# A change to a kernel

A Trainium2 kernel in raw Bass. Each change is traced through the code before it is run; then its result is given, and at the end why.

## The inputs

From the reference program:

~~~python
D_MODEL = 1024
BATCH = 1
SEQ = 256
DEPTH = 1
N_MIXERS = 2
EPS = 1e-5
CONV_WIDTH = 31
CONF_INNER = D_MODEL
SSM_EXPAND = 2
D_INNER = SSM_EXPAND * D_MODEL
SSM_HEAD_DIM = 64
SSM_HEADS = D_INNER // SSM_HEAD_DIM
SSM_GROUPS = 8
SSM_STATE = 128
SSM_CONV = 4
SSD_CHUNK = 128
SSM_CONV_DIM = D_INNER + 2 * SSM_GROUPS * SSM_STATE
SSM_IN_WIDTH = 2 * D_INNER + 2 * SSM_GROUPS * SSM_STATE + SSM_HEADS
N_EXPERTS = 32
TOP_K = 4
D_FF = D_MODEL
SWIGLU_LIMIT = 7.0
SWIGLU_ALPHA = 1.702
MOE_BLOCK = 256
kernel_name = 'hybrid_conformer_mamba2_moe_adaln'
~~~

The reference program's inputs, by name, type and shape:

~~~text
x: float32 [1, 256, 1024]
c: float32 [1, 1024]
ada_w: float32 [1, 1024, 6144]
ada_b: float32 [1, 6144]
mix_norm_g: float32 [1, 1024]
ffn_norm_g: float32 [1, 1024]
conf_pw1_w: float32 [1, 1024, 2048]
conf_pw1_b: float32 [1, 2048]
conf_dw_w: float32 [1, 31, 1024]
conf_dw_b: float32 [1, 1024]
conf_ln_g: float32 [1, 1024]
conf_ln_b: float32 [1, 1024]
conf_pw2_w: float32 [1, 1024, 1024]
conf_pw2_b: float32 [1, 1024]
ssm_in_w: float32 [0, 1024, 6176]
ssm_conv_w: float32 [0, 4, 4096]
ssm_conv_b: float32 [0, 4096]
ssm_dt_bias: float32 [0, 32]
ssm_a_log: float32 [0, 32]
ssm_d: float32 [0, 32]
ssm_norm_g: float32 [0, 2048]
ssm_out_w: float32 [0, 2048, 1024]
router_w: float32 [1, 1024, 32]
router_b: float32 [1, 32]
exp_w1: float32 [1, 32, 1024, 2048]
exp_b1: float32 [1, 32, 2048]
exp_w2: float32 [1, 32, 1024, 1024]
exp_b2: float32 [1, 32, 1024]
final_norm_g: float32 [1024]
~~~

## The kernel

This version passes the check below. Parts that the changes do not touch are left out, as marked.

~~~python
from contextlib import ExitStack
import concourse.bass as bass
from concourse import mybir
F32 = mybir.dt.float32
BF16 = mybir.dt.bfloat16
I32 = mybir.dt.int32
U32 = mybir.dt.uint32
ALU = mybir.AluOpType
ACT = mybir.ActivationFunctionType
AX = mybir.AxisListType
P = 128
EPS = 1e-5
# ... lines 13 to 19 stand in the diff
SHIFTS = 4
BLK = 32
def build_trunk(nc, x, c, ada_w, ada_b, mix_g, ffn_g, pw1_w, pw1_b, dw_w, dw_b, ln_g, ln_b,
                pw2_w, pw2_b, router_w, router_b, exp_w1, exp_b1, exp_w2, exp_b2, final_g, out):
    T, D = x.shape[1], x.shape[2]
    E = router_w.shape[2]
    F = exp_w2.shape[2]
    TAPS = dw_w.shape[1]
    PAD = TAPS - 1
    KT = D // P
    TT = T // P
    H = F // 2
    EXTRA = 8
    NCH = 12
# ... lines 34 to 40 left out
    CH_EXP = len(stream)
    assert E == 32 and T == 2 * WIDE and D == 1024 and NCH == RING and CH_EXP % RING == 0
    ctx = ExitStack()
    with ctx:
        def sb(name, shape, dt=F32):
            return ctx.enter_context(nc.sbuf_tensor(name, shape, dt))
        def sem(name):
            return ctx.enter_context(nc.semaphore(name))
# ... lines 49 to 53 left out
        NB = P // BLK
# ... lines 55 to 69 left out
        onehot = sb("onehot", [P, 2, TT, P])
# ... lines 71 to 76 left out
        xg = sb("xg", [P, 2, KT, WIDE])
# ... lines 78 to 80 left out
        actT = sb("actT", [P, 8, P])
# ... lines 82 to 93 left out
        b1s = sb("b1s", [3 * E, 2 * F], BF16)
        b1f = sb("b1f", [E, 2 * F])[:, :]
        b2f = sb("b2f", [P, H])
        g2half = sb("g2half", [P, H])
        g2full = sb("g2full", [P, D])
        rw = sb("rw", [P, KT, E])
        rb = sb("rb", [E, 1])
        ident = sb("ident", [P, P])
        mean_of = sb("mean_of", [P, P])
# ... lines 103 to 110 stand in the diff
        logit = sb("logit", [P, TT, E])
        top = sb("top", [P, TT, 8])
        topi = sb("topi", [P, TT, 8], U32)
# ... lines 114 to 119 left out
        hits, gates4 = (flat[:, at:at + TT * TOP_K * E].rearrange("p (t k e) -> p t k e", t=TT, k=TOP_K)
                        for at in (D, D + TT * TOP_K * E))
        mask = sb("mask", [P, TT, E])
        mask_bf = sb("mask_bf", [P, TT, E], BF16)
        most = sb("most", [P, 1])
# ... lines 125 to 133 stand in the diff
        fin = sb("fin", [P, TT])
# ... lines 135 to 140 stand in the diff
        S_PS = [bank[6:8], bank[4:6]]
        s_x, s_vec, s_dw, s_b1 = sem("x_in"), sem("vec_in"), sem("dw_in"), sem("b1_in")
        s_rw, s_g2b, s_fng, s_out = sem("rw_in"), sem("late_in"), sem("fng_in"), sem("out_done")
        landed = [sem(f"landed{n}") for n in range(RING)]
        used = sem("chunks_used")
        s_const, s_const_v = sem("const_ready"), sem("const_v_ready")
        p_vec, p_dw, p_x, v_vec, v_dw = sem("vec_turned"), sem("dw_turned"), sem("x_turned"), sem("vcol_ready"), sem("dwcol_ready")
        v_xa, v_xv, s_sq, p_st, s_root, s_rstd = (sem(n) for n in
            ("xT_by_act", "xT_by_dve", "squares_ready", "stat_ready", "root_ready", "rstd_ready"))
        s_cact, s_cwide, s_b1f, s_acc_free = sem("cact_ready"), sem("cwide_ready"), sem("b1_split"), sem("acc_free")
        s_row, p_row, s_mod, s_h = sem("modrow_ready"), sem("modrow_turned"), sem("mod_ready"), sem("h_ready")
        s_glu, s_u, s_sv, s_sa, s_tapw, p_taps, s_pad = (sem(n) for n in
            ("glu_ready", "u_ready", "u_shifted_by_dve", "u_shifted_by_act", "tap_weights_ready", "pe_taps_done", "pads_zeroed"))
        s_conv, s_csq, s_stat, s_m2, s_var = (sem(n) for n in
            ("conv_ready", "conv_squared", "sums_ready", "mean_squared", "variance_ready"))
        s_cent, s_silu, s_eye = sem("centred"), sem("silu_ready"), sem("eye_ready")
        s_nrm = sem("ln_normed")
        p_pw2, s_y2, s_x2, s_n2, s_h2 = sem("pw2_done"), sem("y_scaled"), sem("x2_ready"), sem("x2_normed"), sem("h2_ready")
        p_log, s_logT, p_log2, s_logit = sem("logitsT_done"), sem("logT_ready"), sem("logits_done"), sem("logit_ready")
        p_h2, s_hi, s_rest, s_mid, s_lo = sem("h2_turned"), sem("h_hi"), sem("h_rest"), sem("h_mid"), sem("h_lo")
        s_negm, s_prob, s_mask, p_pos, s_tab = sem("negmax_ready"), sem("prob_ready"), sem("mask_ready"), sem("pos_done"), sem("tables_ready")
        s_h2v, s_lov, s_gate, p_gT, s_gT, p_g2, s_b2g, p_b2, p_x2, s_x2c = (sem(n) for n in
            ("h2_ready_dve", "h_lo_dve", "gate_ready", "gate_turned", "gateT_ready", "g2_spread", "b2g_ready", "b2_done", "x2_turned", "x2_copied"))
        dve = sem("vector_steps")
        pool_s = sem("gpsimd_steps")
        sel_ready, xg_done, xg_ready, oT_done, oT_ready = (sem(n) for n in
            ("select_ready", "gathered", "xg_ready", "onehot_turned", "onehotT_ready"))
        g_clamped, sig_ready, act_ready, aT_done, aT_ready = (sem(n) for n in
# ... lines 169 to 175 stand in the diff
        def w_slot(n):
            return ring[:, n % RING, :]
        def chunk_in(n):
            return landed[n % RING], 16 * (n // RING + 1)
# ... lines 180 to 190 stand in the diff
            pw1_v = pw1_w[0].rearrange("(k p) (h n) -> p h k n", p=P, h=2)
            pw2_v = pw2_w[0].rearrange("(k p) n -> p k n", p=P)
            for n, (what, k) in enumerate(stream):
                if n >= RING:
                    sp.wait_ge(used, n - RING + 1)
                dst = w_slot(n)
                if what == "ada":
                    src = ada_w[0, (k % KT) * P:(k % KT + 1) * P, k // KT * 2048:(k // KT + 1) * 2048]
                elif what == "pw1":
                    dst = dst.rearrange("p (h k n) -> p h k n", h=2, k=KT)
                    src = pw1_v[:, :, :, k * P:(k + 1) * P]
                else:
                    dst = dst.rearrange("p (k n) -> p k n", k=KT)
                    src = pw2_v[:, :, k * 256:(k + 1) * 256]
                sp.dma_start(dst, src).then_inc(landed[n % RING], 16)
                if n == RING - 1:
                    sp.dma_start(rw[:, :, :], router_w[0].rearrange("(k p) e -> p k e", p=P)).then_inc(s_rw, 16)
                    sp.dma_start(rb[:, :], router_b[0].rearrange("(e a) -> e a", a=1)).then_inc(s_rw, 16)
                    sp.dma_start(b1f, exp_b1[0]).then_inc(s_b1, 16)
                    sp.dma_start(g2full[:, :], ada_b[0, 5 * D:6 * D].partition_broadcast(P)).then_inc(s_g2b, 16)
                    for g in range(4):
# ... lines 212 to 218 stand in the diff
                    if q < KT:
# ... lines 220 to 234 stand in the diff
            for t in range(TT):
                sp.wait_ge(s_fin, t + 1)
                sp.dma_start(out[0, t * P:(t + 1) * P, :], acc[:, t, :]).then_inc(s_out, 16)
            sp.wait_ge(s_out, 16 * TT)
        @block.gpsimd
        def _(pool):
            n = [0]
            def step(ins):
                n[0] += 1
                ins.then_inc(pool_s, 1)
            pool.memset(dwrow, 0.0).then_inc(s_pad, 1)
            step(pool.memset(ident[:, :], 0.0))
            step(pool.memset(pick[:, :, :], 0.0))
            step(pool.memset(before[:, :], 1.0))
            pool.wait_ge(pool_s, 3)
            pool.affine_select(out=ident[:, :], in_=ident[:, :], compare_op=ALU.not_equal, fill=1.0,
                               base=0, pattern=[[-1, P]], channel_multiplier=1).then_inc(s_const, 1)
            for r in range(2):
                pool.affine_select(out=pick[:, r, :], in_=pick[:, r, :], compare_op=ALU.not_equal, fill=1.0,
# ... lines 254 to 262 stand in the diff
            pool.memset(ushift, 0.0).then_inc(s_pad, 1)
            for b in (0, 2):
# ... lines 265 to 269 left out
        def _(a):
            n = [0]
            def step(ins):
                n[0] += 1
                ins.then_inc(act_s, 1)
                return n[0]
            def row(v, at, k):
                a.dma_start(vrow[at:at + k, :], v.rearrange("(r b) -> r b", b=P)).then_inc(s_vec, 16)
# ... lines 278 to 312 left out
            def modrow_out(g):
                a.wait_ge(used, number["ada", g * KT + KT - 1] + 1)
# ... lines 315 to 335 left out
            for t in range(KT):
                a.wait_ge(used, number["pw1", t] + 1)
# ... lines 338 to 356 left out
            for m in range(KT):
                a.wait_ge(p_pw2, m // 2 + 1) if m % 2 == 0 else a.wait_ge(used, number["pw2", m // 2] + 1)
# ... lines 359 to 390 left out
                a.activation(hsplit[:, 1, t, d0:d0 + 512], rest[b], ACT.Copy).then_inc(s_mid, 1)
            a.wait_ge(s_negm, 1)
# ... lines 393 to 419 stand in the diff
                                 bank[5 - h][:, 0:q * P].rearrange("p (q s) -> p q s", q=q),
# ... lines 421 to 434 stand in the diff
                    item(it, j, ws)
# ... lines 436 to 446 stand in the diff
            for t in range(TT):
                a.wait_ge(s_ssq, t + 1)
                a.activation(fin[:, t:t + 1], ssq[:, t:t + 1], ACT.Sqrt, scale=1.0 / D,
                             bias=eps[:, 0:1]).then_inc(s_fr, 1)
        @block.vector
        def _(v):
            n = [0]
            def step(ins):
                n[0] += 1
                ins.then_inc(dve, 1)
                return n[0]
            def link(ins):
                v.wait_ge(dve, step(ins))
            step(v.memset(ones_bf[:, :], 1.0))
            step(v.memset(mean_of[:, :], 1.0 / D))
            step(v.memset(slot[:, :, :], -1.0))
            step(v.memset(gate[:, :, :], 0.0))
# ... lines 464 to 475 stand in the diff
                v.wait_ge(p_x, b + 3)
                v.tensor_copy(xT[:, 4 + 2 * b:6 + 2 * b, :],
                              bank[4 + b][:, :].rearrange("p (k s) -> p k s", k=2)).then_inc(v_xv, 1)
            v.wait_ge(s_cact, 1)
            v.tensor_copy(cwide[:, :, :], cact[:, :].unsqueeze(2).to_broadcast([P, KT, 32])).then_inc(s_cwide, 1)
# ... lines 481 to 490 left out
            def modulation(g):
                v.wait_ge(p_row, g + 1)
                turned = bank[0][:, :].rearrange("p (q j r) -> p j q r", q=4, j=4)[:, :, :, 0]
                v.tensor_tensor(modcol[:, g, :].rearrange("p (j q) -> p j q", j=4), turned,
                                vcol[:, AB + 16 * g:AB + 16 * g + 16].rearrange("p (j q) -> p j q", j=4),
                                ALU.add).then_inc(s_mod, 1)
# ... lines 497 to 501 left out
            for k in range(KT):
                v.tensor_scalar(hT[:, k, :], hT[:, k, :], a1[:, k:k + 1], modcol[:, 0, k:k + 1],
                                ALU.mult, ALU.add).then_inc(s_h, 1)
# ... lines 505 to 509 left out
            def tap_weights(t):
                if t >= 2:
                    v.wait_ge(p_taps, t - 1)
                at = NB * (t % 4)
                v.tensor_tensor(taps_w[:, t % 2, :, :, :],
                                wcol[:, t // 4, :, at:at + NB].unsqueeze(3).to_broadcast([P, STEPS, NB, BLK]),
                                eye[:, :].unsqueeze(1).unsqueeze(1).to_broadcast([P, STEPS, NB, BLK]),
                                ALU.mult).then_inc(s_tapw, 1)
            def gated(t):
# ... lines 519 to 521 left out
                v.scalar_tensor_tensor(out=ubuf[:, t % 2, :], in0=bank[1 + t % 2][:, 0:T],
                                       scalar=vcol[:, PB1 + t:PB1 + t + 1], in1=glu[:, t % 2, :],
                                       op0=ALU.add, op1=ALU.mult).then_inc(s_u, 1)
# ... lines 525 to 532 left out
            def sums(t):
# ... lines 534 to 538 left out
                else:
                    v.wait_ge(s_stat, t)
                    v.tensor_tensor(stat[:, 0:T], stat[:, 0:T], conv[:, t, :], ALU.add)
                    v.tensor_tensor(stat[:, T:2 * T], stat[:, T:2 * T], csq[:, t % 2, :], ALU.add).then_inc(s_stat, 1)
# ... lines 543 to 564 left out
            for q in range(4):
                v.tensor_tensor(conv[:, 2 * q:2 * q + 2, :], conv[:, 2 * q:2 * q + 2, :],
                                over_tiles(rstd, 2), ALU.mult).then_inc(s_nrm, 1)
# ... lines 568 to 582 left out
            v.tensor_copy(b1s[0:E, :], b1f).then_inc(s_b1f, 1)
            v.wait_ge(s_b1f, 1)
            v.tensor_tensor(r1, b1f, b1s[0:E, :], ALU.subtract).then_inc(s_b1f, 1)
            v.wait_ge(s_b1f, 2)
            v.tensor_copy(b1s[E:2 * E, :], r1).then_inc(s_b1f, 1)
# ... lines 588 to 590 left out
            v.tensor_tensor(b1s[2 * E:3 * E, :], r1, mid, ALU.subtract).then_inc(s_b1f, 1)
            for m in range(KT):
                v.wait_ge(s_y2, m + 1)
                v.tensor_tensor(xT[:, m, :], xT[:, m, :], glu[:, m % 2, :], ALU.add).then_inc(s_x2, 1)
            v.wait_ge(s_x2, KT)
            rstd_out(3)
            for q in range(5):
                if q < 4:
                    v.tensor_tensor(hT[:, 2 * q:2 * q + 2, :], xT[:, 2 * q:2 * q + 2, :],
                                    over_tiles(rstd, 2), ALU.mult).then_inc(s_n2, 1)
                if q:
                    k = 2 * q - 1
                    v.wait_ge(s_n2, q)
                    v.tensor_scalar(hT[:, k, :], hT[:, k, :], a2[:, k:k + 1], modcol[:, 1, 8 + k:9 + k],
                                    ALU.mult, ALU.add).then_inc(s_h2v, 1)
# ... lines 606 to 608 left out
            v.tensor_tensor(b2g, b2f[:, :], g2half[:, :], ALU.mult).then_inc(s_b2g, 1)
            v.wait_ge(p_log, 1)
            v.wait_ge(s_rw, 32)
            v.tensor_scalar(logT[:, :], bank[6][0:E, 0:T], rb[:, 0:1], None, ALU.add).then_inc(s_logT, 1)
# ... lines 613 to 617 left out
            v.tensor_scalar(negm[:, :], top[:, :, 0], -1.0, None, ALU.mult).then_inc(s_negm, 1)
# ... lines 619 to 636 left out
                v.tensor_tensor(hsplit[:, 2, t, d0:d0 + 512], rest[b], hsplit[:, 1, t, d0:d0 + 512],
                                ALU.subtract).then_inc(s_lov, 1)
# ... lines 639 to 668 stand in the diff
            link(v.reciprocal(rp4[:, :], psum4[:, :]))
            for t in range(TT):
                step(v.tensor_scalar(gatek[:, t, :], prob[:, t, :], rp4[:, t:t + 1], None, ALU.mult))
            v.wait_ge(dve, n[0])
            for t in range(TT):
                step(v.tensor_tensor(gates4[:, t, :, :], hits[:, t, :, :],
                                     gatek[:, t, :].unsqueeze(2).to_broadcast([P, TOP_K, E]), ALU.mult))
# ... lines 676 to 683 left out
            def take_b2():
                v.wait_ge(p_b2, 1)
                v.wait_ge(s_x2c, 4)
                for t in range(TT):
                    for r in range(2):
# ... lines 689 to 705 stand in the diff
                    v.wait_ge(u_clamped, i2 + (h + 1))
                    v.wait_ge(g_clamped, i2 + (h + 1))
                    v.scalar_tensor_tensor(out=u_lim[h][:, 0:c], in0=u_lim[h][:, 0:c], scalar=1.0,
                                           in1=g_lim[h][:, 0:c], op0=ALU.add, op1=ALU.mult).then_inc(mid_act, 1)
                for h in range(2):
                    v.wait_ge(mid_act, i2 + (h + 1))
# ... lines 712 to 765 stand in the diff
                    v.tensor_copy(most[:, :], eps[:, :]).then_inc(x_sel, 1)
                    v.wait_ge(x_sel, i + 1)
# ... lines 768 to 771 left out
            for t in range(TT):
# ... lines 773 to 775 left out
                v.scalar_tensor_tensor(out=acc[:, t, :], in0=acc[:, t, :], scalar=frstd[:, t:t + 1], in1=fng,
                                       op0=ALU.mult, op1=ALU.mult).then_inc(s_fin, 1)
# ... lines 778 to 784 stand in the diff
            for k in range(KT):
                for t in range(TT):
                    ins = tr(bank[2 + k // 2][:, (k % 2) * T + t * P:(k % 2) * T + (t + 1) * P],
                             acc[:, t, k * P:(k + 1) * P], ident[:, :])
                if k % 2:
                    ins.then_inc(p_x, 1)
            def mean(b, src, k):
                return mm(bank[b][:, 0:T], mean_of[:, :], src[:, k, :], start=(k == 0), stop=(k == KT - 1))
# ... lines 793 to 798 left out
            def ada(kk):
# ... lines 800 to 807 left out
                ins.then_inc(used, 1)
# ... lines 809 to 836 left out
            for t in range(KT):
# ... lines 838 to 850 left out
                ins.then_inc(used, 1)
# ... lines 852 to 859 left out
            mm(bank[5][:, :], mean_of[:, :], stat, start=True, stop=True).then_inc(p_st, 1)
# ... lines 861 to 877 left out
            second_y.then_inc(used, 1)
            for m in range(2, KT):
# ... lines 880 to 891 left out
                ins.then_inc(used if m % 2 else p_pw2, 1)
# ... lines 893 to 918 left out
            mm(pos[:, 0:E], before[:, :], mask_bf[:, 0, :], start=True, stop=True)
            mm(pos[:, E:2 * E], ones_bf[:, :], mask_bf[:, 0, :], start=True, stop=False)
            mm(pos[:, E:2 * E], before[:, :], mask_bf[:, 1, :], start=False, stop=True)
            mm(pos[:, 2 * E:3 * E], ones_bf[:, :], mask_bf[:, 0, :], start=True, stop=False)
            mm(pos[:, 2 * E:3 * E], ones_bf[:, :], mask_bf[:, 1, :], start=False, stop=True).then_inc(p_pos, 1)
            def turn_onehot(b):
# ... lines 925 to 932 stand in the diff
                        for t in range(TT):
                            ins = mm(bank[4 + k // per][:, k % per * m:(k % per + 1) * m],
# ... lines 935 to 944 stand in the diff
                                     ysb[64 * r:64 * r + 64, 0, :], start=True, stop=True)
                    ins.then_inc(sc_done, 1)
# ... lines 947 to 973 stand in the diff
                for f in range(KT):
# ... lines 975 to 987 stand in the diff
                i, i2, b = it * UNROLL, it * (2 * UNROLL) + 2 * j, j
# ... lines 989 to 1017 stand in the diff
            ins.then_inc(p_gT, 1)
# ... lines 1019 to 1022 left out
            for r in range(2):
                for t in range(TT):
                    g = (2 * r + t) * E
# ... lines 1026 to 1031 stand in the diff
                    item(it, j, ws)
            wl = pe.value_load(wide[0:1, E:E + 1], min_val=0, max_val=1)
            pe.wait_ge(y_ready, E + 1)
# ... lines 1035 to 1058 stand in the diff
def kernel(**inputs):
    import numpy as np
# ... lines 1061 to 1072 left out
~~~

## The check

Each version is built for the chip and then run in the instruction-level simulator with its race detector on. The run must end, and the outputs must be finite and agree with the reference within bounds. A version can fail by a data race, a semaphore race, a deadlock, NaN or inf, wrong values, a read of memory that it has not written, or a refusal by the build. The simulator fills memory that was never written with NaN and refuses most reads of bytes that still belong to an earlier tile.

## Change 1, to the kernel above

~~~diff
--- before.py
+++ after.py
@@ -13,7 +13,8 @@
 LIMIT = 7.0
 ALPHA = 1.702
 TOP_K = 4
-NARROW = 64
+SMALL = 32
+MIDDLE = 64
 WIDE = 128
 RING = 12
 UNROLL = 2
@@ -103,8 +104,9 @@
         ones_bf = sb("ones_bf", [P, P], BF16)
         before = sb("before", [P, P], BF16)
         pick = sb("pick", [P, 2, P])
-        iota_n = sb("iota_n", [P, 2, NARROW])
-        iota_w = sb("iota_w", [P, 2, WIDE])
+        iota_s = sb("iota_s", [P, P // SMALL, SMALL])
+        iota_m = sb("iota_m", [P, P // MIDDLE, MIDDLE])
+        iota_w = sb("iota_w", [P, WIDE])
         iota_e = sb("iota_e", [P, E])
         eps = sb("eps", [P, 1])
         logT = sb("logT", [E, T])
@@ -125,9 +127,18 @@
         over = sb("over", [P, E])
         wide = sb("wide", [P, E + 2], I32)
         extras = sb("extras", [P, 1], I32)
-        slot = sb("slot", [P, TT, E + 1])
-        gate = sb("gate", [P, TT, E + 1])
-        bsel = sb("bsel", [3 * E, E + 1], BF16)
+        slot = sb("slot", [P, TT, E + 2])
+        gate = sb("gate", [P, TT, E + 2])
+        bsel = sb("bsel", [3 * E, E + 2], BF16)
+        extra_n = sb("extra_n", [P, 1])
+        ranked = sb("ranked", [P, E])
+        ranked_e = sb("ranked_e", [P, E], U32)
+        key = sb("key", [P, E])
+        tie = sb("tie", [P, E])
+        seq = sb("seq", [P, E + 2], I32)
+        nexte = sb("nexte", [1, E], I32)
+        xwide = sb("xwide", [1, EXTRA], I32)
+        over2 = sb("over2", [P, E])
         onehot_bf = sb("onehot_bf", [P, 2, TT, WIDE], BF16)
         bias_of = sb("bias_of", [3 * E, 2, WIDE], BF16)
         ssq = sb("ssq", [P, TT])
@@ -135,6 +146,7 @@
         frstd = sb("frstd", [P, TT])
         first = sb("first", [P, E])
         order = sb("order", [P, EXTRA])
+        orderw = sb("orderw", [P, EXTRA])
         eidx = sb("eidx", [1, EXTRA], I32)
         fng = xT[:, 0:4, :].rearrange("p k s -> p (k s)")
         bank = [ctx.enter_context(nc.psum_tensor(f"bank{n}", [P, 512], F32)) for n in range(8)]
@@ -169,7 +181,7 @@
             ("g_clamped", "sigmoid_ready", "act_ready", "act_turned", "actT_ready"))
         y_ready, sc_done, acc_done, u_clamped, mid_act = (sem(n) for n in
             ("y_ready", "scattered", "accumulated", "u_clamped", "glu_product"))
-        x_sp, x_sel = sem("extra_experts"), sem("extra_selected")
+        s_xcol, x_sel, s_seq = sem("extra_columns"), sem("extra_selected"), sem("sequence_ready")
         s_sum, s_ssq, s_fr, s_fin, s_ff = sem("sum_ready"), sem("sumsq_ready"), sem("final_root"), sem("final_scaled"), sem("final_rstd")
         block = ctx.enter_context(nc.Block())
         C0, MG, FG, PB1, DB, LG, LB, PB2, AB = 0, 8, 16, 24, 40, 48, 56, 64, 72
@@ -180,11 +192,20 @@
         def widths(eng, it):
             return [eng.value_load(wide[0:1, bass.ds(it * UNROLL + j, 1)], min_val=0, max_val=1)
                     for j in range(UNROLL + 2)]
-        def either(eng, is_wide, emit):
+        SIZES = [(MIDDLE, WIDE), (SMALL, MIDDLE)]
+        TOPS = E // 2 - 1
+        LATE = TOPS // 2
+        def either(eng, is_wide, sizes, emit):
             with eng.If(is_wide > 0):
-                emit(True)
+                emit(sizes[1])
             with eng.Else():
-                emit(False)
+                emit(sizes[0])
+        def parts(m):
+            return 2 if m == WIDE else P // m
+        def span(m):
+            return D // parts(m)
+        def up_to(m, n, r):
+            return bank[2 * r + n][:, :] if m == WIDE else bank[n][m * r:m * r + m, 0:span(m)]
         @block.sync
         def _(sp):
             sp.dma_start(acc[:, :, :], x[0].rearrange("(t p) d -> p t d", p=P)).then_inc(s_x, 16)
@@ -212,7 +233,7 @@
                         sp.dma_start(b2f[g * E:(g + 1) * E, :],
                                      exp_b2[0, :, g // 2 * H:(g // 2 + 1) * H]).then_inc(s_g2b, 16)
             w1_rows = exp_w1[0].rearrange("e (k p) n -> e k p n", p=P)
-            w2_rows = exp_w2[0].rearrange("e (q a p) n -> e q p a n", p=P, a=2)
+            w2_rows = exp_w2[0].rearrange("e (q p a) n -> e q p (a n)", p=P, a=2)
             def expert(i, e):
                 for q in range(NCH):
                     sp.wait_ge(used, i * NCH + (CH_EXP + q - RING + 1))
@@ -220,15 +241,16 @@
                         dst = w_slot(q)
                         src = w1_rows[bass.ds(e, 1), q, :, :].rearrange("e p n -> (e p) n")
                     else:
-                        dst = w_slot(q).rearrange("p (a n) -> p a n", a=2)
-                        src = w2_rows[bass.ds(e, 1), q - KT, :, :, :].rearrange("e p a n -> (e p) a n")
+                        dst = w_slot(q)
+                        src = w2_rows[bass.ds(e, 1), q - KT, :, :].rearrange("e p n -> (e p) n")
                     sp.dma_start(dst, src).then_inc(landed[q], 16)
-            with sp.Fori(0, E) as e:
-                expert(e, e)
-            sp.wait_ge(s_tab, 1)
+            expert(0, 0)
+            sp.wait_ge(s_seq, 4)
+            with sp.Fori(1, E) as i:
+                e = sp.value_load(nexte[0:1, bass.ds(i, 1)], min_val=0, max_val=E - 1)
+                expert(i, e)
             more = sp.value_load(extras[0:1, 0:1], min_val=0, max_val=EXTRA)
             with sp.If(more > 0):
-                sp.wait_ge(x_sp, 1)
                 with sp.Fori(0, more) as i:
                     e = sp.value_load(eidx[0:1, bass.ds(i, 1)], min_val=0, max_val=E - 1)
                     expert(i + E, e)
@@ -254,9 +276,11 @@
                                    base=-(64 + 32 * r), pattern=[[0, P]], channel_multiplier=1).then_inc(s_const, 1)
             pool.affine_select(out=before[:, :], in_=before[:, :], compare_op=ALU.is_gt, fill=0.0,
                                base=0, pattern=[[1, P]], channel_multiplier=-1).then_inc(s_const, 1)
-            pool.iota(iota_w[:, :, :], pattern=[[WIDE, 2], [1, WIDE]], base=0, channel_multiplier=0,
+            pool.iota(iota_w[:, :], pattern=[[1, WIDE]], base=0, channel_multiplier=0,
                       allow_small_or_imprecise_dtypes=True).then_inc(s_const, 1)
-            pool.iota(iota_n[:, :, :], pattern=[[0, 2], [1, NARROW]], base=0, channel_multiplier=0,
+            pool.iota(iota_m[:, :, :], pattern=[[0, P // MIDDLE], [1, MIDDLE]], base=0, channel_multiplier=0,
+                      allow_small_or_imprecise_dtypes=True).then_inc(s_const, 1)
+            pool.iota(iota_s[:, :, :], pattern=[[0, P // SMALL], [1, SMALL]], base=0, channel_multiplier=0,
                       allow_small_or_imprecise_dtypes=True).then_inc(s_const, 1)
             pool.iota(iota_e[:, :], pattern=[[1, E]], base=0, channel_multiplier=0,
                       allow_small_or_imprecise_dtypes=True).then_inc(s_const, 1)
@@ -393,27 +417,27 @@
             for t in range(TT):
                 a.activation(prob[:, t, :], top[:, t, 0:TOP_K], ACT.Exp, bias=negm[:, t:t + 1],
                              accum_out=psum4[:, t:t + 1]).then_inc(s_prob, 1)
-            def xg_out(cnt, b, w):
+            def xg_out(cnt, b, m):
                 a.wait_ge(xg_done, cnt)
-                if w:
+                if m == WIDE:
                     a.activation(xg[:, b, 0:4, :], bank[4][:, :].rearrange("p (k s) -> p k s", k=4), ACT.Copy)
                     a.activation(xg[:, b, 4:8, :], bank[5][:, :].rearrange("p (k s) -> p k s", k=4),
                                  ACT.Copy).then_inc(xg_ready, 1)
                 else:
-                    a.activation(xg[:, b, :, 0:NARROW], bank[4][:, :].rearrange("p (k s) -> p k s", k=KT),
+                    a.activation(xg[:, b, :, 0:m], bank[4][:, 0:KT * m].rearrange("p (k s) -> p k s", k=KT),
                                  ACT.Copy).then_inc(xg_ready, 1)
             def oT_out(cnt, b):
                 a.wait_ge(oT_done, cnt)
                 a.activation(onehotT[:, b, :, :], bank[6][:, 0:TT * P].rearrange("p (t s) -> p t s", t=TT),
                              ACT.Copy).then_inc(oT_ready, 1)
-            def sigmoids(i2, w):
-                c = H if w else H // 2
+            def sigmoids(i2, m):
+                c = 4 * m
                 for h in range(2):
                     a.wait_ge(g_clamped, i2 + (h + 1))
                     a.activation(act[:, h * c:(h + 1) * c], g_lim[h][:, 0:c], ACT.Sigmoid,
                                  scale=ALPHA).then_inc(sig_ready, 1)
-            def actT_out(i2, w):
-                q = 4 if w else 2
+            def actT_out(i2, m):
+                q = KT * m // WIDE // 2
                 for h in range(2):
                     a.wait_ge(aT_done, i2 + (h + 1))
                     a.activation(actT[:, q * h:q * h + q, :],
@@ -421,14 +445,15 @@
                                  ACT.Copy).then_inc(aT_ready, 1)
             def item(it, j, ws):
                 i, i2 = it * UNROLL, it * (2 * UNROLL) + 2 * j
-                either(a, ws[j + 1], lambda w: sigmoids(i2, w))
-                either(a, ws[j + 2], lambda w: xg_out(i + (j + 2), 1 - j, w))
+                either(a, ws[j + 1], SIZES[j], lambda m: sigmoids(i2, m))
+                either(a, ws[j + 2], SIZES[1 - j], lambda m: xg_out(i + (j + 2), 1 - j, m))
                 oT_out(i + (j + 2), 1 - j)
-                either(a, ws[j + 1], lambda w: actT_out(i2, w))
+                either(a, ws[j + 1], SIZES[j], lambda m: actT_out(i2, m))
             a.wait_ge(s_tab, 1)
             w0 = a.value_load(wide[0:1, 1:2], min_val=0, max_val=1)
             oT_out(1, 0)
-            either(a, w0, lambda w: xg_out(1, 0, w))
+            either(a, w0, SIZES[0], lambda m: xg_out(1, 0, m))
+            a.wait_ge(s_seq, 4)
             with a.Fori(0, E // UNROLL) as it:
                 ws = widths(a, it)
                 for j in range(UNROLL):
@@ -436,11 +461,12 @@
             more = a.value_load(extras[0:1, 0:1], min_val=0, max_val=EXTRA)
             with a.If(more > 0):
                 with a.Fori(0, more) as i:
+                    xw = a.value_load(xwide[0:1, bass.ds(i, 1)], min_val=0, max_val=1)
                     with a.If(i > 0):
                         oT_out(i + (E + 1), 0)
-                        xg_out(i + (E + 1), 0, True)
-                    sigmoids(i * 2 + 2 * E, True)
-                    actT_out(i * 2 + 2 * E, True)
+                        either(a, xw, SIZES[0], lambda m: xg_out(i + (E + 1), 0, m))
+                    either(a, xw, SIZES[0], lambda m: sigmoids(i * 2 + 2 * E, m))
+                    either(a, xw, SIZES[0], lambda m: actT_out(i * 2 + 2 * E, m))
             for t in range(TT):
                 a.wait_ge(s_sum, 1)
                 a.activation(ring[:, t, 0:D], acc[:, t, :], ACT.Square, accum_out=ssq[:, t:t + 1]).then_inc(s_ssq, 1)
@@ -464,12 +490,18 @@
             step(v.memset(bsel[:, :], 0.0))
             v.memset(ysb[:, :, :], 0.0).then_inc(y_ready, 1)
             step(v.memset(wide[:, :], 0))
+            step(v.memset(seq[:, 0:1], 0))
+            step(v.memset(seq[:, 1:2], 1))
+            step(v.memset(seq[:, E + 1:E + 2], E + 1))
             v.memset(eps[:, :], EPS).then_inc(s_const_v, 1)
             v.wait_ge(dve, n[0])
             v.wait_ge(s_const_v, 1)
-            v.wait_ge(s_const, 7)
+            v.wait_ge(s_const, 8)
             for b in range(3):
-                step(v.tensor_copy(bsel[E * b:E * b + E, 0:E], ident[0:E, 0:E]))
+                step(v.tensor_copy(bsel[E * b:E * b + E, 1:E + 1], ident[0:E, 0:E]))
+            step(v.tensor_scalar(tie[:, :], iota_e[:, :], -1.0, float(E - 1), ALU.mult, ALU.add))
+            v.wait_ge(dve, n[0])
+            step(v.memset(tie[:, 0:1], -float(E * E * E)))
             v.tensor_reduce(eye[:, :], ident[:, :].rearrange("p (j c) -> p c j", j=SHIFTS), AX.X, ALU.add
                             ).then_inc(s_eye, 1)
             for b in range(2):
@@ -639,30 +671,30 @@
             rest_of(0)
             rest_of(1)
             v.wait_ge(p_pos, 1)
-            link(v.scalar_tensor_tensor(out=slot[:, :, 0:E], in0=bank[0][:, 0:TT * E].rearrange("p (t e) -> p t e", t=TT),
+            link(v.scalar_tensor_tensor(out=slot[:, :, 1:E + 1], in0=bank[0][:, 0:TT * E].rearrange("p (t e) -> p t e", t=TT),
                                         scalar=1.0, in1=mask[:, :, :], op0=ALU.add, op1=ALU.mult))
-            link(v.tensor_scalar(slot[:, :, 0:E], slot[:, :, 0:E], -1.0, None, ALU.add))
+            link(v.tensor_scalar(slot[:, :, 1:E + 1], slot[:, :, 1:E + 1], -1.0, None, ALU.add))
             counts = bank[0][:, TT * E:TT * E + E]
-            step(v.tensor_scalar(wide[:, 1:E + 1], counts, float(NARROW), None, ALU.is_gt))
-            link(v.tensor_scalar(over[:, :], counts, float(WIDE), None, ALU.is_gt))
-            link(v.tensor_reduce(most[:, :], over[:, :], AX.X, ALU.add))
-            step(v.tensor_scalar(wide[:, E + 1:E + 2], most[:, :], 0.0, None, ALU.is_gt))
-            v.tensor_copy(extras[:, :], most[:, :]).then_inc(s_tab, 1)
+            v.tensor_scalar(wide[:, 1:2], counts[:, 0:1], float(MIDDLE), None, ALU.is_gt).then_inc(s_tab, 1)
+            step(v.scalar_tensor_tensor(out=key[:, :], in0=counts, scalar=float(E), in1=tie[:, :],
+                                        op0=ALU.mult, op1=ALU.add))
+            step(v.tensor_scalar(over[:, :], counts, float(WIDE), None, ALU.is_gt))
+            step(v.tensor_scalar(over2[:, :], counts, float(WIDE + MIDDLE), None, ALU.is_gt))
             rest_of(2)
             rest_of(3)
             v.wait_ge(s_tab, 1)
-            def select(i, b, w, second=0):
-                iota = iota_w[:, second, :] if w else iota_n[:, :, :].rearrange("p a s -> p (a s)")
-                m = WIDE if w else NARROW
+            def select(e, b, m):
+                iota = {SMALL: iota_s[:, :, :].rearrange("p a s -> p (a s)"), WIDE: iota_w[:, :],
+                        MIDDLE: iota_m[:, :, :].rearrange("p a s -> p (a s)")}[m]
                 for t in range(TT):
-                    v.tensor_scalar(onehot[:, b, t, :], iota, slot[:, t, bass.ds(i, 1)], None,
+                    v.tensor_scalar(onehot[:, b, t, :], iota, slot[:, t, bass.ds(e, 1)], None,
                                     ALU.is_equal).then_inc(sel_ready, 1)
-                    v.tensor_scalar(onehot_bf[:, b, t, 0:m], iota[:, 0:m], slot[:, t, bass.ds(i, 1)], None,
+                    v.tensor_scalar(onehot_bf[:, b, t, 0:m], iota[:, 0:m], slot[:, t, bass.ds(e, 1)], None,
                                     ALU.is_equal).then_inc(sel_ready, 1)
-                v.tensor_copy(bias_of[:, b, 0:m], bsel[:, bass.ds(i, 1)].to_broadcast([3 * E, m])
+                v.tensor_copy(bias_of[:, b, 0:m], bsel[:, bass.ds(e, 1)].to_broadcast([3 * E, m])
                               ).then_inc(sel_ready, 1)
             w0 = v.value_load(wide[0:1, 1:2], min_val=0, max_val=1)
-            either(v, w0, lambda w: select(0, 0, w))
+            either(v, w0, SIZES[0], lambda m: select(1, 0, m))
             low(1)
             low(3)
             v.wait_ge(s_prob, TT)
@@ -689,17 +721,17 @@
                         ins = v.tensor_tensor(acc[:, t, r * H:(r + 1) * H], acc[:, t, r * H:(r + 1) * H],
                                               S_PS[t][r][:, :], ALU.add)
                 ins.then_inc(acc_done, 1)
-            def accumulate(i2, i, t):
+            def accumulate(i2, at, t):
                 v.wait_ge(sc_done, i2 + t + 1)
                 for r in range(2):
                     ins = v.scalar_tensor_tensor(out=acc[:, t, r * H:(r + 1) * H], in0=S_PS[t][r][:, :],
-                                                 scalar=gate[:, t, bass.ds(i, 1)],
+                                                 scalar=gate[:, t, bass.ds(at, 1)],
                                                  in1=acc[:, t, r * H:(r + 1) * H], op0=ALU.mult, op1=ALU.add)
                 ins.then_inc(acc_done, 1)
-            def activations(i2, w):
-                c = H if w else H // 2
+            def activations(i2, m):
+                c = 4 * m
                 for h in range(2):
-                    g_ps, u_ps = (bank[2 * h + n][:, :] if w else bank[n][:, h * c:(h + 1) * c] for n in range(2))
+                    g_ps, u_ps = (bank[2 * h + n][:, :] if m == WIDE else bank[n][:, h * c:(h + 1) * c] for n in range(2))
                     v.tensor_scalar(g_lim[h][:, 0:c], g_ps, LIMIT, None, ALU.min).then_inc(g_clamped, 1)
                     v.tensor_scalar(u_lim[h][:, 0:c], u_ps, LIMIT, -LIMIT, ALU.min, ALU.max).then_inc(u_clamped, 1)
                 for h in range(2):
@@ -712,54 +744,92 @@
                     v.wait_ge(sig_ready, i2 + (h + 1))
                     v.tensor_tensor(act[:, h * c:(h + 1) * c], act[:, h * c:(h + 1) * c], u_lim[h][:, 0:c],
                                     ALU.mult).then_inc(act_ready, 1)
-            def y_out(w):
-                if w:
+            def y_out(m):
+                if m == WIDE:
                     v.tensor_tensor(ysb[:, 0, :], bank[2][:, :], g2full[:, 0:H], ALU.mult)
                     v.tensor_tensor(ysb[:, 1, :], bank[3][:, :], g2full[:, H:], ALU.mult).then_inc(y_ready, 1)
                 else:
                     v.tensor_tensor(ysb[:, 0, :], bank[2][:, :], g2half[:, :], ALU.mult).then_inc(y_ready, 1)
-            def item(it, j, ws):
-                i, i2 = it * UNROLL, it * (2 * UNROLL) + 2 * j
+            def item(it, j, ws, es):
+                i2 = it * (2 * UNROLL) + 2 * j
                 ch = it * (UNROLL * NCH) + (CH_EXP + NCH * j)
-                def select_next(w):
+                def select_next(m):
                     v.wait_ge(used, ch - 4)
-                    select(i + (j + 1), 1 - j, w)
-                either(v, ws[j + 2], select_next)
+                    select(es[j + 2], 1 - j, m)
+                either(v, ws[j + 2], SIZES[1 - j], select_next)
                 for t in range(TT):
-                    accumulate(i2, i + j, t)
-                def middle(w):
+                    accumulate(i2, es[j], t)
+                def middle(m):
                     v.wait_ge(used, ch + KT)
-                    activations(i2, w)
+                    activations(i2, m)
                     v.wait_ge(used, ch + NCH)
-                    y_out(w)
-                either(v, ws[j + 1], middle)
+                    y_out(m)
+                either(v, ws[j + 1], SIZES[j], middle)
+            v.wait_ge(dve, n[0])
+            for r in range(E // 8):
+                at = slice(8 * r, 8 * r + 8)
+                link(v.max(ranked[:, at], key[:, :]))
+                link(v.max_index(ranked_e[:, at], ranked[:, at], key[:, :]))
+                if r < E // 8 - 1:
+                    link(v.match_replace(key[:, :], ranked[:, at], key[:, :], -float(E * E * E * E)))
+            late, early, rest_e = slice(0, LATE), slice(LATE, TOPS), slice(TOPS, E - 1)
+            for where, ranks, most_rows in ((slice(3, E + 1, 4), early, MIDDLE), (slice(5, E + 1, 4), late, MIDDLE),
+                                            (slice(2, E + 1, 2), rest_e, SMALL)):
+                step(v.tensor_scalar(wide[:, where], ranked[:, ranks], E * (most_rows + 1) - 0.5, None, ALU.is_gt))
+                step(v.tensor_scalar(seq[:, where], ranked_e[:, ranks], 1.0, None, ALU.add))
+                step(v.tensor_copy(nexte[0:1, slice(where.start - 1, E, where.step)], ranked_e[0:1, ranks]))
+            link(v.tensor_reduce(most[:, :], over2[:, :], AX.X, ALU.add))
+            v.tensor_scalar(wide[:, E + 1:E + 2], most[:, :], 0.0, None, ALU.is_gt).then_inc(s_seq, 1)
+            link(v.tensor_reduce(extra_n[:, :], over[:, :], AX.X, ALU.add))
+            v.tensor_copy(extras[:, :], extra_n[:, :]).then_inc(s_seq, 1)
             link(v.tensor_scalar(first[:, :], iota_e[:, :], -1.0, float(E), ALU.mult, ALU.add))
+            link(v.scalar_tensor_tensor(out=first[:, :], in0=over2[:, :], scalar=2.0 * E, in1=first[:, :],
+                                        op0=ALU.mult, op1=ALU.add))
             link(v.tensor_tensor(first[:, :], first[:, :], over[:, :], ALU.mult))
             link(v.max(order[:, :], first[:, :]))
-            v.tensor_scalar(eidx[:, :], order[0:1, :], -1.0, float(E), ALU.mult, ALU.add).then_inc(x_sp, 1)
-            v.wait_ge(x_sp, 1)
+            link(v.tensor_scalar(orderw[:, :], order[:, :], 2.0 * E, None, ALU.is_gt))
+            v.tensor_copy(xwide[:, :], orderw[0:1, :]).then_inc(s_seq, 1)
+            link(v.scalar_tensor_tensor(out=order[:, :], in0=orderw[:, :], scalar=-2.0 * E, in1=order[:, :],
+                                        op0=ALU.mult, op1=ALU.add))
+            v.tensor_scalar(eidx[:, :], order[0:1, :], -1.0, float(E), ALU.mult, ALU.add).then_inc(s_seq, 1)
+            v.wait_ge(s_seq, 4)
+            def prepare_extra(e):
+                step(v.tensor_scalar(slot[:, :, E + 1:E + 2], slot[:, :, bass.ds(e + 1, 1)], float(-WIDE), None, ALU.add))
+                v.tensor_copy(bsel[:, E + 1:E + 2], bsel[:, bass.ds(e + 1, 1)]).then_inc(s_xcol, 1)
             e0 = v.value_load(eidx[0:1, 0:1], min_val=0, max_val=E)
-            step(v.tensor_scalar(slot[:, :, E:E + 1], slot[:, :, bass.ds(e0, 1)], float(-WIDE), None, ALU.add))
-            step(v.tensor_copy(bsel[:, E:E + 1], bsel[:, bass.ds(e0, 1)]))
+            prepare_extra(e0)
+            v.wait_ge(s_xcol, 1)
             take_b2()
             v.wait_ge(dve, n[0])
             v.wait_ge(acc_done, 1)
             with v.Fori(0, E // UNROLL) as it:
                 ws = widths(v, it)
+                es = [v.value_load(seq[0:1, bass.ds(it * UNROLL + j, 1)], min_val=0, max_val=E + 1)
+                      for j in range(UNROLL + 2)]
                 for j in range(UNROLL):
-                    item(it, j, ws)
-            for t in range(TT):
-                accumulate(2 * E, E, t)
+                    item(it, j, ws, es)
+            last_e = v.value_load(seq[0:1, E:E + 1], min_val=0, max_val=E + 1)
+            for t in range(TT):
+                accumulate(2 * E, last_e, t)
             more = v.value_load(extras[0:1, 0:1], min_val=0, max_val=EXTRA)
             with v.If(more > 0):
                 with v.Fori(0, more) as i:
                     e = v.value_load(eidx[0:1, bass.ds(i, 1)], min_val=0, max_val=E - 1)
+                    xw = v.value_load(xwide[0:1, bass.ds(i, 1)], min_val=0, max_val=1)
+                    def chosen(m):
+                        v.wait_ge(s_xcol, i + 1)
+                        select(E + 1, 0, m)
+                    def up_done(m):
+                        v.wait_ge(used, i * NCH + (CH_EXP + E * NCH + KT))
+                        activations(i * 2 + 2 * E, m)
+                    def down_done(m):
+                        v.wait_ge(used, i * NCH + (CH_EXP + E * NCH + NCH))
+                        y_out(m)
                     with v.If(i > 0):
-                        select(e, 0, True, second=1)
-                    v.wait_ge(used, i * NCH + (CH_EXP + E * NCH + KT))
-                    activations(i * 2 + 2 * E, True)
-                    v.wait_ge(used, i * NCH + (CH_EXP + E * NCH + NCH))
-                    y_out(True)
+                        prepare_extra(e)
+                        either(v, xw, SIZES[0], chosen)
+                    either(v, xw, SIZES[0], up_done)
+                    either(v, xw, SIZES[0], down_done)
                     for t in range(TT):
                         accumulate(i * 2 + (2 * E + 2), e + 1, t)
                     v.wait_ge(acc_done, i * 2 + (2 * E + 5))
@@ -778,7 +848,7 @@
         @block.tensor
         def _(pe):
             mm, tr = pe.matmul, pe.transpose
-            pe.wait_ge(s_const, 7)
+            pe.wait_ge(s_const, 8)
             pe.wait_ge(s_vec, 16 * 9)
             tr(bank[0][:, 0:120], vrow[0:120, :], ident[0:120, 0:120]).then_inc(p_vec, 1)
             pe.wait_ge(s_x, 16)
@@ -925,8 +995,7 @@
                 for t in range(TT):
                     ins = tr(bank[6][:, t * P:(t + 1) * P], onehot[:, b, t, :], ident[:, :])
                 ins.then_inc(oT_done, 1)
-            def gather(b, w):
-                m = WIDE if w else NARROW
+            def gather(b, m):
                 per = 512 // m
                 for k in range(KT):
                     for part in range(3):
@@ -935,10 +1004,10 @@
                                      hsplit[:, part, t, k * P:(k + 1) * P], onehot_bf[:, b, t, 0:m],
                                      start=(part == 0 and t == 0), stop=(part == 2 and t == TT - 1))
                 ins.then_inc(xg_done, 1)
-            def scatter(b, w):
+            def scatter(b, m):
                 for t in range(TT):
                     for r in range(2):
-                        if w:
+                        if m == WIDE:
                             ins = mm(S_PS[t][r][:, :], onehotT[:, b, t, :], ysb[:, r, :], start=True, stop=True)
                         else:
                             ins = mm(S_PS[t][r][:, :], onehotT[64 * r:64 * r + 64, b, t, :],
@@ -947,27 +1016,26 @@
             def arrived(i, q):
                 pe.wait_ge(landed[q], i * 16 + 16 * (CH_EXP // RING + 1))
                 return w_slot(q)
-            def up_bias(b, w):
+            def up_bias(b, m):
                 for n in range(2):
-                    for h in range(2):
-                        m, dst = (WIDE, bank[2 * h + n][:, :]) if w else (NARROW, bank[n][64 * h:64 * h + 64, :])
-                        mm(dst, bias_of[:, b, 0:m], b1s[:, n * F + h * H:n * F + (h + 1) * H],
-                           start=True, stop=False)
-            def up(i, b, w, ks):
+                    for r in range(parts(m)):
+                        at = n * F + r * span(m)
+                        mm(up_to(m, n, r), bias_of[:, b, 0:m], b1s[:, at:at + span(m)], start=True, stop=False)
+            def up(i, b, m, ks):
                 for k in ks:
                     wk = arrived(i, k)
                     for n in range(2):
-                        for h in range(2):
-                            m, dst = (WIDE, bank[2 * h + n][:, :]) if w else (NARROW, bank[n][64 * h:64 * h + 64, :])
-                            ins = mm(dst, xg[:, b, k, 0:m], wk[:, n * F + h * H:n * F + (h + 1) * H],
+                        for r in range(parts(m)):
+                            at = n * F + r * span(m)
+                            ins = mm(up_to(m, n, r), xg[:, b, k, 0:m], wk[:, at:at + span(m)],
                                      start=False, stop=(k == KT - 1))
                     ins.then_inc(used, 1)
-            def down(i, i2, w):
-                q = 4 if w else 2
+            def down(i, i2, m):
+                q = KT * m // WIDE // 2
                 for h in range(2):
                     pe.wait_ge(act_ready, i2 + (h + 1))
                     for n in range(q):
-                        ins = tr(bank[5 - h][:, n * P:(n + 1) * P], act[:, (h * q + n) * P:(h * q + n + 1) * P],
+                        ins = tr(bank[5 - h][:, n * P:(n + 1) * P], act[:, bass.ds((h * q + n - n % 2) * P + n % 2, P, 2)],
                                  ident[:, :])
                     ins.then_inc(aT_done, 1)
                 pe.wait_ge(aT_ready, i2 + 1)
@@ -975,13 +1043,13 @@
                     if f == q:
                         pe.wait_ge(aT_ready, i2 + 2)
                     wk = arrived(i, KT + f // 2) if f % 2 == 0 else wk
+                    at = f // (2 * q) * m
+                    sides = 2 if m == SMALL else 1
+                    row = m * (f % sides)
                     for r in range(2):
-                        if w:
-                            dst, lhsT = bank[2 + r][:, :], actT[:, f, :]
-                        else:
-                            dst, lhsT = bank[2][64 * r:64 * r + 64, :], actT[:, f % 4, 64 * (f // 4):64 * (f // 4) + 64]
-                        ins = mm(dst, lhsT, wk[:, f % 2 * D + r * H:f % 2 * D + (r + 1) * H],
-                                 start=(f == 0), stop=(f == KT - 1))
+                        dst = bank[2 + r][:, :] if m == WIDE else bank[2][64 * r + row:64 * r + row + m, :]
+                        ins = mm(dst, actT[:, f % (2 * q), at:at + m], wk[:, f % 2 * D + r * H:f % 2 * D + (r + 1) * H],
+                                 start=(f < sides), stop=(f >= KT - sides))
                     if f % 2:
                         ins.then_inc(used, 1)
             def item(it, j, ws):
@@ -989,29 +1057,29 @@
                 i = i + j
                 pe.wait_ge(xg_ready, i + 1)
                 pe.wait_ge(oT_ready, i + 1)
-                def first(w):
-                    if w:
+                def first(m):
+                    if m == WIDE:
                         pe.wait_ge(y_ready, i + 1)
-                    up_bias(b, w)
-                    up(i, b, w, range(2))
-                either(pe, ws[j + 1], first)
+                    up_bias(b, m)
+                    up(i, b, m, range(2))
+                either(pe, ws[j + 1], SIZES[j], first)
                 pe.wait_ge(y_ready, i + 1)
                 pe.wait_ge(acc_done, i2 + 1)
-                either(pe, ws[j], lambda w: scatter(1 - b, w))
-                either(pe, ws[j + 1], lambda w: up(i, b, w, range(2, KT)))
+                either(pe, ws[j], SIZES[1 - j], lambda m: scatter(1 - b, m))
+                either(pe, ws[j + 1], SIZES[j], lambda m: up(i, b, m, range(2, KT)))
                 pe.wait_ge(sel_ready, i * 5 + 10)
                 pe.wait_ge(acc_done, i2 + 3)
-                either(pe, ws[j + 2], lambda w: gather(1 - b, w))
+                either(pe, ws[j + 2], SIZES[1 - j], lambda m: gather(1 - b, m))
                 turn_onehot(1 - b)
                 pe.wait_ge(xg_ready, i + 2)
-                either(pe, ws[j + 1], lambda w: down(i, i2, w))
+                either(pe, ws[j + 1], SIZES[j], lambda m: down(i, i2, m))
             pe.wait_ge(s_tab, 1)
             w0 = pe.value_load(wide[0:1, 1:2], min_val=0, max_val=1)
             pe.wait_ge(sel_ready, 5)
             turn_onehot(0)
             pe.wait_ge(s_lo, 2)
             pe.wait_ge(s_lov, 2)
-            either(pe, w0, lambda w: gather(0, w))
+            either(pe, w0, SIZES[0], lambda m: gather(0, m))
             pe.wait_ge(s_gate, TT)
             for t in range(TT):
                 ins = tr(bank[7][:, t * P:(t + 1) * P], gate4[:, t, :, :].rearrange("p r e -> p (r e)"), ident[:, :])
@@ -1026,6 +1094,7 @@
                     ins = mm(S_PS[t][r][:, :], gateT4[g:g + E, t * P:(t + 1) * P], b2g[g:g + E, :],
                              start=True, stop=True)
             ins.then_inc(p_b2, 1)
+            pe.wait_ge(s_seq, 4)
             with pe.Fori(0, E // UNROLL) as it:
                 ws = widths(pe, it)
                 for j in range(UNROLL):
@@ -1035,24 +1104,27 @@
             pe.wait_ge(oT_ready, E + 1)
             pe.wait_ge(xg_ready, E + 1)
             pe.wait_ge(acc_done, 2 * E + 1)
-            either(pe, wl, lambda w: scatter(1, w))
+            either(pe, wl, SIZES[1], lambda m: scatter(1, m))
             more = pe.value_load(extras[0:1, 0:1], min_val=0, max_val=EXTRA)
             with pe.If(more > 0):
                 with pe.Fori(0, more) as i:
+                    xw = pe.value_load(xwide[0:1, bass.ds(i, 1)], min_val=0, max_val=1)
                     with pe.If(i > 0):
                         pe.wait_ge(sel_ready, i * 5 + 5 * (E + 1))
                         pe.wait_ge(acc_done, i * 2 + (2 * E + 3))
                         turn_onehot(0)
-                        gather(0, True)
+                        either(pe, xw, SIZES[0], lambda m: gather(0, m))
                     pe.wait_ge(xg_ready, i + (E + 1))
                     pe.wait_ge(y_ready, i + (E + 1))
-                    up_bias(0, True)
-                    up(i + E, 0, True, range(KT))
+                    def all_up(m):
+                        up_bias(0, m)
+                        up(i + E, 0, m, range(KT))
+                    either(pe, xw, SIZES[0], all_up)
                     pe.wait_ge(acc_done, i * 2 + (2 * E + 3))
-                    down(i + E, i * 2 + 2 * E, True)
+                    either(pe, xw, SIZES[0], lambda m: down(i + E, i * 2 + 2 * E, m))
                     pe.wait_ge(y_ready, i + (E + 2))
                     pe.wait_ge(oT_ready, i + (E + 1))
-                    scatter(0, True)
+                    either(pe, xw, SIZES[0], lambda m: scatter(0, m))
 _INS = ["x", "c", "ada_w", "ada_b", "mix_norm_g", "ffn_norm_g", "conf_pw1_w", "conf_pw1_b", "conf_dw_w",
         "conf_dw_b", "conf_ln_g", "conf_ln_b", "conf_pw2_w", "conf_pw2_b", "router_w", "router_b",
         "exp_w1", "exp_b1", "exp_w2", "exp_b2", "final_norm_g"]
~~~

### Trace

1. The diff, hunk by hunk.
 - Constants: `NARROW` becomes `SMALL = 32` and `MIDDLE = 64`.
 - Iotas: `iota_s`, `iota_m`, and a 2-D `iota_w`; `s_const` rises from 7 to 8.
 - `slot`, `gate`, `bsel` gain a column; new `key`, `tie`, `ranked`, `ranked_e`, `seq`, `nexte`, `xwide`, `over2`, `orderw`, `extra_n`.
 - `x_sp` gives way to `s_xcol` and `s_seq`.
 - `SIZES`, `parts`, `span`, `up_to` define the layouts in banks 0 to 3.
 - Sync: the w2 view becomes `(q p a)`; expert order comes from `nexte`.
 - Scalar: `xg_out`, `sigmoids`, `actT_out` take `m`; the extras become sized.
 - Vector: expert columns move to 1..E; ranking, `seq`, the extras column, `accumulate` by `seq`.
 - Tensor: up in `parts(m)` row blocks, strided transposes of `act`, down with `sides`, scatter by `m`.

2. Constants on gpsimd. Is 8 the right count? Increments: ident 1, pick 2, before 1, then `iota_w`, `iota_m`, `iota_s`, `iota_e`: 8. Both `wait_ge(s_const, 8)` match it.

3. Ranking indices. TOPS = 15, LATE = 7. `slice(3, 33, 4)` has 8 positions and `early` has ranks 7 to 14, 8. `slice(5, 33, 4)` has 7 and `late` has 7. `slice(2, 33, 2)` has 16 and `rest_e` covers 15 to 30, 16. The `nexte` slices start one lower and hold 8, 7 and 16. Expert 0 gets `-float(E * E * E)` = -32768, below any other key even with its count term of at most 8192, so it takes rank 31, which no slice uses. The shapes agree.

4. Can an even position need more than 64 rows? Rank 15 above 64 would need 16 experts of at least 65, 1040 assignments, while T * TOP_K is 1024. Odd positions use `(MIDDLE, WIDE)`, and overflow beyond 128 goes to extras, of which at most 7 exist. `key > E * (most_rows + 1) - 0.5` equals count > most_rows because the tie lies in 0..31. The size choice is sound.

5. Column numbering. `seq[0] = 0` points at gate column 0, which is zeroed; `seq[1] = 1` is expert 0; `seq[33] = 33` is the extra column. First trip, j = 0: `accumulate(i2, es[0], t)` uses column 0, and the next selection is `es[2] = seq[2]`. Last trip, it = 15, j = 1: `es[3] = seq[33]`, inside E + 2 = 34. The gate writer is left out; the old `accumulate` also read column e + 1 for expert e, so the numbering is unchanged.

6. With no extras, `eidx` is 32, and `prepare_extra` reads `slot` column 33 and writes it in place: in bounds, and set to -1 earlier. The resulting -129 matches no iota.

7. Does a reader of `seq`, `wide`, `nexte` or `xwide` start early? The `step` writes are followed by `link(v.tensor_reduce(most...))`, whose wait covers every earlier `dve` count, and only then comes the first `s_seq` increment. Sync, scalar and tensor wait for `s_seq` 4 before their loops, and vector does before `prepare_extra`. Ordered.

8. Up at SMALL: `parts` 4, `span` 256, target `bank[n][32r:32r+32, 0:256]`. Do four opening matmuls in one bank clear each other's bits? The Trainium skill, on PSUM, gives a zero region as the bank times the 32-partition quadrants written, so blocks at 0, 32, 64, 96 are independent. Partition 32r+s, column col, then holds feature 256r + col.

9. Activations at SMALL: c = 4 * 32 = 128. Half h writes `act[:, h * c:(h + 1) * c]`: columns 0..127, then 128..255. Scalar writes each sigmoid half, then vector multiplies that half in place and raises `act_ready`, to i2 + 1 for the first and i2 + 2 for the second.

10. Transposes. The new operand is `act[:, bass.ds((h * q + n - n % 2) * P + n % 2, P, 2)]`, 128 columns at step 2.
 - WIDE, q = 4, c = 512: h = 0 covers 0..511 and h = 1 covers 512..1023. Each half stays in its own columns.
 - MIDDLE, q = 2, c = 256: h = 0 covers 0..255 and h = 1 starts at 256. Also inside.
 - SMALL, q = 32 * 8 // 128 // 2 = 1, so n is only 0. h = 0: start 0, columns 0, 2, ..., 254. h = 1: start 128, columns 128, 130, ..., 382.

11. Is the h = 0 read at SMALL ordered after its writers? It reads columns 128..254, which belong to half 1. The only wait before it is `pe.wait_ge(act_ready, i2 + (h + 1))` with h = 0, met by the first product. The second, `v.tensor_tensor(act[:, h * c:(h + 1) * c], ...)` with h = 1, comes after that increment and writes 128..255. The i2 + 2 wait stands only before the next transpose. The earlier `xg_ready` wait concerns the gather. Nothing orders vector's write of 128..255 against the tensor read. The half-1 sigmoid on scalar is not covered either, since the half-0 product waits only for `sig_ready` i2 + 1.

12. Values at SMALL. The w2 view makes chunk q, partition p, side a the feature 256q + 2p + a. Down uses `actT[:, f % 2, ...]`, so slice 1 must hold columns 1 + 2p of each block. The h = 1 transpose delivers 128 + 2p, of which those from 256 on are left from a larger expert (or old). Even without the race, all odd f products are wrong. Position 1 is MIDDLE or WIDE and wrote at least columns 0..511, so 382 is written and in bounds.

13. Is SMALL reached? Even positions hold ranks 15 to 30. With 1024 assignments over 32 experts the mean is 32, so ordinary routing puts many of those at 32 or fewer, and `wide` is 0 there.

14. Remaining places. Down at SMALL accumulates even and odd f in rows 0 and 32 of each 64; `start=(f < sides)` opens each quadrant once. Scatter with 64 rows sums the two partials because `iota_s` repeats every 32. `gather` has `per` 16, bank 4 only, as `xg_out` reads. These close.

15. Weighing. The SMALL path is taken almost surely. There the first transpose reads the second half of `act` with no wait for it, and the second reads wrong columns. The unordered access is met first and does not depend on the values; wrong values would follow from the same expression. The forecast is a data race on `act` between tensor and vector (and scalar).

Verdict before the run: it fails with a data race (chance of passing: 4 in 100).

### Result

The version failed with a data race.

~~~text
RaceCondition: Single-core race (core 0)
READ(act) without proper synchronization with prior op WRITE(act) which is DVE instruction #298, but this READ is only synchronized with DVE instructions through #297.
Prior Instruction I-1828 : DVE TensorTensor wait:S[sigmoid_ready]>=R[DVE_tmp_1769] out=[dt.float32@act_set+128:[[1024, 128], [1, 128]]] in=[dt.float32@act_set+128:[[1024, 128], [1, 128]], dt.float32@scratch_set+1536:[[2048, 128], [1, 128]]] op=AluOpType.mult  update:S[act_ready]++1
Current Instruction I-3659 :  PE Matmult wait:S[act_ready]>=R[PE_tmp_3164] out=[dt.float32@bank5_set:[[512, 128], [1, 128]]] in=[dt.float32@ident_set:[[128, 128], [1, 128]], dt.float32@act_set:[[1024, 128], [2, 128]]] start_tensor_calc=True stop_tensor_calc=True is_transpose=True tile_size=(128, 128) tile_position=(0, 0)  update:S[act_turned]++1
~~~

## Trying a fix

Steps 10 to 12 found it. I-3659 is the SMALL transpose for h = 0: 128 columns of `act` at step 2, waiting for the first `act_ready` only, while I-1828 (DVE #298) writes columns 128 to 255. Both SMALL transposes need both halves, and the second must start at column 1.

~~~diff
--- before.py
+++ after.py
@@ -1034,7 +1034,8 @@
                 q = KT * m // WIDE // 2
                 for h in range(2):
-                    pe.wait_ge(act_ready, i2 + (h + 1))
+                    pe.wait_ge(act_ready, i2 + (2 if m == SMALL else h + 1))
                     for n in range(q):
-                        ins = tr(bank[5 - h][:, n * P:(n + 1) * P], act[:, bass.ds((h * q + n - n % 2) * P + n % 2, P, 2)],
+                        f = h * q + n
+                        ins = tr(bank[5 - h][:, n * P:(n + 1) * P], act[:, bass.ds((f - f % 2) * P + f % 2, P, 2)],
                                  ident[:, :])
                     ins.then_inc(aT_done, 1)
~~~

At SMALL the first transpose now waits for both products and reads columns 0, 2 to 254; the second reads 1, 3 to 255, which are the features down expects in slices 0 and 1. At MIDDLE and WIDE `h * q` is even, so starts and waits are unchanged. No semaphore count moves, and vector raises both increments without needing a transpose, so no new deadlock arises. The remaining risk is a fault in ranking or in the left-out lines that the race hid. Chance of passing: 85 in 100.

The patched version passed the check.

The pass confirms wait and column start together; neither was run alone, and the patched version was not run on a chip. The patch cures the fault: each `SMALL` transpose takes every second column of both halves, so the added wait is order the read needs. No part of the change is undone.

## Why change 1 failed

The deciding rule is the code's own wait count: a read must wait for the count of the last half it touches. Before the change the transposes took consecutive blocks of 128 columns, and q blocks made up exactly one half at either width, so the first count was enough.

A run on a chip could meet the same early read, depending on timing: the Trainium skill's architecture page says engines run in parallel and synchronize only through semaphores.

The trace in hindsight. Steps 9 and 10 and the vector part of step 11 decided it, and step 12 found the second part of the repair. The last sentence of step 11 is false, and so is "(and scalar)" in step 15. Before `down`, tensor waits for `xg_ready` at `i + 2`. Scalar raises that count in `xg_out`, which follows both sigmoids of the same item in scalar's in-order stream, so the half-1 sigmoid is ordered before the transpose. Only vector's second product was not, and it is the write that the message names. Recounted and holding: 8 constants, slices of 8, 7 and 16, 16 * 65 = 1040 against 1024, `seq[33]`, `per` 16, columns 128..382.

Step 13 rested on likely routing; the 128-column write settles that `SMALL` is reached. Step 5 leaned on the left-out gate writer, though a printed call, `accumulate(i * 2 + (2 * E + 2), e + 1, t)`, supports the numbering, and the patched version passed with it. Step 12's wrong values were not run: the failing run stopped at the race, and the patched version corrects the column start as well.

To carry over. When a change gives a new tile size or a new stride to a read of a buffer that is filled in parts, recompute for every size the first and last column of each read, and compare them with the parts whose semaphore counts the reader has waited for.
